# A change to a kernel

A Trainium2 kernel in raw Bass. Each change is traced through the code before it is run; then its result is given, and at the end why.

## The inputs

From the reference program:

~~~python
D_MODEL = 1024
BATCH = 1
SEQ = 256
DEPTH = 2
CHUNK = 64
HEAD_DIM = 64
N_Q_HEADS = 8
N_KV_HEADS = 2
ATTN_WIDTH = N_Q_HEADS * HEAD_DIM
KV_WIDTH = N_KV_HEADS * HEAD_DIM
WINDOW = 128
WINDOW_CHUNKS = WINDOW // CHUNK
ROPE_DIM = HEAD_DIM // 4
ROPE_THETA = 500000.0
CONV_WIDTH = D_MODEL // 2
CONV_KERNEL = 31
SSM_WIDTH = D_MODEL // 2
SSM_GROUP = 16
SSM_GROUPS = SSM_WIDTH // SSM_GROUP
SSM_STATE = 64
N_BRANCH = 3
D_FF = -(-8 * D_MODEL // (3 * 256)) * 256
EPS = 1e-6
DT_MIN = 1e-3
DT_MAX = 1e-1
NEG_INF = -1e30
OFF_K = ATTN_WIDTH
OFF_V = OFF_K + KV_WIDTH
OFF_CA = OFF_V + KV_WIDTH
OFF_CB = OFF_CA + CONV_WIDTH
OFF_SU = OFF_CB + CONV_WIDTH
OFF_G = OFF_SU + SSM_WIDTH
IN_WIDTH = OFF_G + N_BRANCH * D_MODEL
kernel_name = "hybrid_swa_conformer_s5_adaln_trunk"
~~~

The reference program's inputs, by name, type and shape:

~~~text
x: float32 [1, 256, 1024]
c: float32 [1, 1024]
positions: int32 [1, 256]
w_mod: float32 [2, 1024, 6144]
b_mod: float32 [2, 6144]
norm1_g: float32 [2, 1024]
w_in: float32 [2, 1024, 5376]
attn_sinks: float32 [2, 8]
w_attn_o: float32 [2, 512, 1024]
conv_dw_w: float32 [2, 31, 512]
conv_dw_b: float32 [2, 512]
conv_ln_g: float32 [2, 512]
conv_ln_b: float32 [2, 512]
conv_pw_w: float32 [2, 512, 1024]
ssm_a_re: float32 [2, 32, 64]
ssm_a_im: float32 [2, 32, 64]
ssm_log_dt: float32 [2, 32]
ssm_b_re: float32 [2, 32, 64, 16]
ssm_b_im: float32 [2, 32, 64, 16]
ssm_c_re: float32 [2, 32, 16, 64]
ssm_c_im: float32 [2, 32, 16, 64]
ssm_d: float32 [2, 512]
ssm_glu_a: float32 [2, 512, 1024]
ssm_glu_b: float32 [2, 512, 1024]
w_out: float32 [2, 1024, 1024]
norm2_g: float32 [2, 1024]
w_ffn_in: float32 [2, 1024, 5632]
w_ffn_out: float32 [2, 2816, 1024]
final_norm_g: float32 [1024]
~~~

## The kernel

This version passes the check below. Parts that the changes do not touch are left out, as marked.

~~~python
from contextlib import ExitStack
import numpy as np
import concourse.bass as bass
from concourse import mybir
ALU = mybir.AluOpType
ACT = mybir.ActivationFunctionType
F32 = mybir.dt.float32
F32R = mybir.dt.float32r
I32 = mybir.dt.int32
AX_X = mybir.AxisListType.X
P = 128
D = 1024
T = 256
DEPTH = 2
DK = D // P
HEAD = 64
NQ = 8
# ... lines 18 to 20 left out
TAPS = 31
PAD = TAPS - 1
CW = 512
CT = CW // P
ST = 16
GROUP = 16
# ... lines 27 to 39 left out
C2 = float(np.float32(np.round((TWO_PI - C1) * 2**22) / 2**22))
C3 = float(np.float32(TWO_PI - C1 - C2))
# ... lines 42 to 50 stand in the diff
        names += [("fg", n), ("fu", n)]
        if n:
            names += [("fo", n - 1)]
    return names + [("fo", FK // 2 - 1)]
NAMES = block_names()
NB = len(NAMES)
AT = {name: i for i, name in enumerate(NAMES)}
N_UNITS = {"ao": 2, "cp": 2, "gla": 2, "glb": 2}
UNIT0 = [sum(N_UNITS.get(NAMES[j][0], 1) for j in range(i)) for i in range(NB + 1)]
# ... lines 60 to 85 stand in the diff
def mod_ends_at(l, i):
    return [3 * m[0] + m[1] for m in mods_at(l, i) if m[2] == DK - 1] if i >= 0 else []
def used(mi):
    return (mi // NB) * UNITS + UNIT0[mi % NB + 1]
def plan_loads():
    items = [("mod", 0, 0, k) for k in range(DK)]
# ... lines 92 to 95 left out
    count, slot_of, landed, after = [0] * N_RAW, {}, {}, {}
    owner = [None] * N_RAW
    for n, item in enumerate(items):
# ... lines 99 to 119 left out
def trunk(nc, A, out):
    with ExitStack() as ctx:
        def sb(name, shape, dt=F32):
            return ctx.enter_context(nc.sbuf_tensor(name, shape, dt))
        def sem(name):
            return ctx.enter_context(nc.semaphore(name))
        bank = [ctx.enter_context(nc.psum_tensor(f"bank{n}", [P, 512], F32)) for n in range(8)]
        b_mod, b_y = bank[2], bank[3]
        b_bu = [bank[4], bank[5]]
        b_s, b_t = bank[6], bank[7]
# ... lines 130 to 142 left out
        prod = [sb(f"prod{n}", [P, 4, T]) for n in range(2)]
# ... lines 144 to 146 left out
        yc = sb("yc", [P, CT, T])
        qT = h[:, 0:4, :]
        kT = sb("kT", [P, T])
        vv = sb("vv", [P, 3, P])
        rtmp = m[:, 0:2, :]
        pr = h[:, 4:6, :].rearrange("p a b -> p (a b)").rearrange("p (t k) -> p t k", t=4)
        pT = h[:, 6:8, :].rearrange("p a b -> p (a b)").rearrange("p (t k) -> p t k", t=4)
        tmp = sb("tmp", [P, 2, T])
        rinv = sb("rinv", [P, T])
        vT = mean = rinv
        modrow = sb("modrow", [P, 512])
        cosr = sb("cosr", [P, T])
        sinr = sb("sinr", [P, T])
        iota = sb("iota", [P, T])
        ident = sb("ident", [P, P])
        ones = sb("ones", [P, P])
        rot = sb("rot", [P, P])
        consts = sb("consts", [P, 16])
        rows = prod[1][:, 0, 0:P]
        ldt = sb("ldt", [ST, 2])
        ldtr = prod[1][0:ST, 0, P:2 * P]
        taps = prod[0][0:TAPS, 0:2, :].rearrange("p a b -> p (a b)")
# ... lines 169 to 171 left out
        sink = sb("sink", [P, DEPTH, NQ])
# ... lines 173 to 175 left out
        cact = sb("cact", [P, DK])
        cact32 = sb("cact32", [P, DK, 32])
        small = sb("small", [P, 24, ST])
        bn = yc[:, 0:2, :].rearrange("p a (s i) -> p a s i", i=GROUP)
        cn = yc[:, 2:4, :].rearrange("p a (s n) -> p a s n", n=HEAD)
# ... lines 181 to 192 left out
        posi = modrow[:, 0:T].bitcast(I32)
        s_const, s_const2, s_bc, s_x = sem("const_landed"), sem("late_const_landed"), sem("bc_landed"), sem("x_landed")
        s_rows = [sem(f"rows_landed{l}") for l in range(DEPTH)]
# ... lines 196 to 198 left out
        s_dve, s_act = sem("dve_step"), sem("act_step")
        s_out = sem("out_stored")
        ldt_spread, vec_tr, vec_cp, x_tr, x_cp, silu_c, c_ready = (
            sem(n) for n in "ldt_spread vec_tr vec_cp x_tr x_cp silu_c c_ready".split())
        mod_row, mod_tr, mod_ready = (
            sem(n) for n in "mod_row mod_tr mod_ready".split())
        sq_ready, stat_ready, rms_ready, h_ready, hhi_ready, hlo_ready = (
            sem(n) for n in "sq_ready stat_ready rms_ready h_ready hhi_ready hlo_ready".split())
# ... lines 207 to 209 left out
        qk_ready, rot_ready, rope_ready, vt_ready, v_ready = (
            sem(n) for n in "qk_ready rot_ready rope_ready vt_ready v_ready".split())
# ... lines 212 to 215 left out
        gate_ready, ao_read, cp_read, glsig_ready, gl_read, gl_done = (
            sem(n) for n in "gate_ready ao_read cp_read glsig_ready gl_read gl_done".split())
# ... lines 218 to 221 left out
        rope_ang, rope_sin, rope_tab, tab_ang, tab_sin, tab_ready = (
            sem(n) for n in "rope_ang rope_sin rope_tab tab_ang tab_sin tab_ready".split())
        fin_ready, fin_tr, fin_cp = (
            sem(n) for n in "fin_ready fin_tr fin_cp".split())
        w_in, w_ffn_in = A["w_in"], A["w_ffn_in"]
# ... lines 227 to 253 stand in the diff
                k4 = dst.rearrange("p (k n) -> p k n", k=4)
                if kind in ("su", "ca", "cb", "ga", "gc", "gs", "kv"):
# ... lines 256 to 266 left out
                if kind == "wo":
                    return [(k8, by_k(A["w_out"], l)[:, :, n * BC:(n + 1) * BC])]
                if kind in ("fg", "fu"):
# ... lines 270 to 287 stand in the diff
                    sp.wait_ge(s_lo[e], LO_NO[(was[1], was[2])] + 1)
                elif was:
                    sp.wait_ge(s_modused, MOD_NO[was] + 1)
                dst = raw[SLOT[item]][:, :]
                if item[0] == "mod":
# ... lines 293 to 303 stand in the diff
            sp.wait_ge(s_out, 32)
        @block.tensor
        def _(pe):
            mm = nc.tensor.matmul
# ... lines 308 to 327 left out
            def mod_block(l, ng, k):
                item = ("mod", l, ng, k)
                pe.wait_ge(s_land[SLOT[item]], LANDED[item])
                if MOD_NO[item] == 0:
# ... lines 332 to 337 stand in the diff
                last.then_inc(s_modused, 1)
            def mod_columns(n):
# ... lines 340 to 343 left out
            def mean_square(n):
                if n == 0:
                    pe.wait_ge(s_const2, 16 * 5)
# ... lines 347 to 372 left out
            def ssm_out(l, pair):
# ... lines 374 to 379 left out
                for c, w in enumerate((0, 2, 2, 1)):
                    for t in (2 * pair, 2 * pair + 1):
                        r = 32 * (t % 4)
                        half = (t // 4) % 2
                        last = mm(b_y[r:r + 32, half * T:(half + 1) * T], cl[:, w, t // 4, r:r + 32], prod[t % 2][:, c, :],
# ... lines 385 to 403 stand in the diff
                j, g = divmod(r, 2)
                p = slice(g * HEAD, (g + 1) * HEAD)
                if r == 0:
                    pe.wait_ge(rope_ready, 3 * l + 3)
# ... lines 408 to 441 left out
            def conv_stat(l, n):
                if n == 0:
                    pe.wait_ge(at_lo, 4 * (l + 1))
                pe.wait_ge(conv_ready if n == 0 else csq_ready, l + 1)
                src = yc[:, :, :] if n == 0 else uc[:, :, 0:T]
                for c in range(CT):
                    last = mm(b_t[:, n * T:(n + 1) * T], ones[:, :], src[:, c, :], start=(c == 0), stop=(c == CT - 1), skip_group_check=True)
                last.then_inc(csum_ready if n == 0 else cvar_ready, 1)
            def bc_transposes(l, n):
# ... lines 451 to 458 left out
                for c in range(CT):
# ... lines 460 to 466 stand in the diff
                pe.wait_ge(s_lo[lo_engine(i)], LO_NO[(l, i)] + 1)
# ... lines 468 to 478 left out
                elif kind in ("ao", "cp", "gla", "glb"):
                    if n == 0 and kind != "gla":
                        pe.wait_ge({"ao": at_lo, "cp": c_lo, "glb": ys_lo}[kind], {"ao": 4 * (l + 1), "cp": l + 1, "glb": l + 1}[kind])
                    for half in range(2):
                        o = unit_bank(l, i, half)
                        for c in range(2):
                            cols = slice((2 * half + c) * P, (2 * half + c + 1) * P)
                            for k in range(4):
# ... lines 487 to 493 stand in the diff
                    if n == 0:
                        pe.wait_ge(cstd_ready, l + 1)
                    for c in range(DK):
# ... lines 497 to 500 left out
                                         n == 0 and k == 0 and c % 2 == 0, n == NF - 1 and k == 1)
# ... lines 502 to 508 stand in the diff
                    for c in range(2):
                        for k in range(DK):
# ... lines 511 to 572 stand in the diff
                for k in range(DK):
# ... lines 574 to 590 left out
        def _(act):
            step = Steps(s_act)
            fn = nc.scalar.activation
            def halves(ap):
                return ap.rearrange("p (c t) -> p c t", c=2)
# ... lines 596 to 622 left out
            def mix_hi(l, c):
                act.wait_ge(h_ready, H_PER_LAYER * l + H0["wo"] + c + 1)
                fn(hhi[:, 2 * c:2 * c + 2, :], h[:, 2 * c:2 * c + 2, :], ACT.Copy).then_inc(hhi_ready, 1)
            def mod_copy(n):
                act.wait_ge(s_modused, DK * (n + 1))
                if n:
# ... lines 629 to 634 stand in the diff
                act.wait_ge(prep_arg, l + 1)
                fn(small[:, 6, :], small[:, 5, :], ACT.Sin)
                fn(small[:, 7, :], small[:, 5, :], ACT.Sin, scale=0.5).then_inc(prep_sin, 1)
            def bc_copy(l, n):
                act.wait_ge(bc_tr, 4 * l + n + 1)
                src = b_y[:, :].rearrange("p (c s) -> p c s", c=CT)
                if n < 2:
                    fn(bl[:, n], src, ACT.Copy).then_inc(bc_cp, 1)
# ... lines 643 to 647 left out
            def table(l, n):
                q = slice(4 * n, 4 * n + 4)
                act.wait_ge(tab_ang, 4 * l + n + 1)
                fn(stab[:, q, :], m[:, :, :], ACT.Sin, scale=2 * PI_LOW)
                fn(ctab[:, q, :], m[:, :, :], ACT.Sin, scale=PI_LOW).then_inc(tab_sin, 1)
            def softmax_exp(l, r):
                n = 4 * l + r
                act.wait_ge(mx_ready, n + 1)
                if n:
                    act.wait_ge(pt_ready, n)
                for t in range(4):
                    fn(pr[:, t, :], b_s[:, t * KEYS:(t + 1) * KEYS], ACT.Exp, bias=nmx[:, t:t + 1], scale=HEAD ** -0.5, accum_out=den[:, t:t + 1])
                fn(esink[:, :], esink[:, :], ACT.Exp).then_inc(ex_ready, 1)
            def probs_copy(l, r):
                act.wait_ge(pt_ready, 4 * l + r + 1)
                fn(pT[:, :, :], b_t[:, :].rearrange("p (t q) -> p t q", t=4), ACT.Copy).then_inc(pt_copied, 1)
            def att_hi(l, r):
                j, g = divmod(r, 2)
                p = slice(g * HEAD, (g + 1) * HEAD)
                act.wait_ge(pv_ready, 4 * l + r + 1)
                fn(bhi[p, :, j * P:(j + 1) * P], b_t[p, :].rearrange("p (t q) -> p t q", t=4), ACT.Copy).then_inc(at_hi, 1)
            def conv_mean(l):
                act.wait_ge(csum_ready, l + 1)
                fn(mean[:, :], b_t[:, 0:T], ACT.Copy, scale=1.0 / CW).then_inc(mean_ready, 1)
                act.wait_ge(cent_ready, l + 1)
                fn(uc[:, :, 0:T], yc[:, :, :], ACT.Square).then_inc(csq_ready, 1)
# ... lines 674 to 683 left out
            def ssm_hi(l):
                act.wait_ge(y_used, 2 * (l + 1))
                act.wait_ge(s_unit, used(l * NB + AT[("cp", 1)]))
                fn(bhi[:, :, :], ys[:, :, :], ACT.Copy).then_inc(ys_hi, 1)
            def post(l, i):
# ... lines 689 to 707 left out
                elif kind == "glb":
                    for half in range(2):
# ... lines 710 to 712 left out
                        fn(prod[half][:, 0:2, :], halves(b), ACT.Sigmoid).then_inc(glsig_ready, 1)
                elif kind == "fg":
# ... lines 715 to 718 left out
                    fn(gate[:, a:a + 2, :], halves(b), ACT.Silu).then_inc(silu_ready, 1)
                elif kind == "fu":
                    act.wait_ge(act_ready, l * NF + n + 1)
                    if n >= 2:
# ... lines 723 to 771 stand in the diff
                    if NAMES[i][0] == "gla":
# ... lines 773 to 786 left out
        def _(dve):
            step = Steps(s_dve)
            V = nc.vector
            def then(ins):
                dve.wait_ge(s_dve, step(ins))
            def bcast(ap, n):
                return ap.rearrange("p (a o) -> p a o", o=1).to_broadcast([ap.shape[0], ap.shape[1], n])
            def rows4(ap, n):
                return ap.rearrange("p (o t) -> p o t", o=1).to_broadcast([P, n, T])
            def halves(ap):
                return ap.rearrange("p (c t) -> p c t", c=2)
# ... lines 798 to 808 left out
            def reduce_angle(dst, src, k):
                then(V.tensor_scalar(k, src, 1.0 / TWO_PI, ROUND, ALU.mult, ALU.add))
                then(V.tensor_scalar(k, k, ROUND, None, ALU.subtract))
                then(V.scalar_tensor_tensor(out=dst, in0=k, scalar=-C1, in1=src, op0=ALU.mult, op1=ALU.add))
                then(V.scalar_tensor_tensor(out=dst, in0=k, scalar=-C2, in1=dst, op0=ALU.mult, op1=ALU.add))
                then(V.scalar_tensor_tensor(out=dst, in0=k, scalar=-C3, in1=dst, op0=ALU.mult, op1=ALU.add))
                return V.tensor_scalar(dst, dst, PI_LOW, -PI_LOW, ALU.min, ALU.max)
# ... lines 816 to 846 left out
            def bc_source(l, n):
# ... lines 848 to 863 left out
                else:
# ... lines 865 to 867 left out
                    for g in range(2):
                        last = V.tensor_scalar(csrc[:, :, g * HEAD:(g + 1) * HEAD], cn[:, n - 2], consts[:, 4 + g:5 + g], None, ALU.mult)
                last.then_inc(bc_src, 1)
            def table(l, n):
                k = prod[0][:, :, :]
                if l or n:
                    dve.wait_ge(tab_sin, 4 * l + n)
                then(V.tensor_tensor(m[:, :, :], rows4(iota[:, :], 4), bcast(small[:, 9, 4 * n:4 * n + 4], T), ALU.mult))
                then(V.tensor_scalar(k, m[:, :, :], ROUND, None, ALU.add))
                then(V.tensor_scalar(k, k, ROUND, None, ALU.subtract))
                V.tensor_tensor(m[:, :, :], m[:, :, :], k, ALU.subtract).then_inc(tab_ang, 1)
            def table_cos(l, n):
                q = slice(4 * n, 4 * n + 4)
                dve.wait_ge(tab_sin, 4 * l + n + 1)
                then(V.tensor_tensor(ctab[:, q, :], ctab[:, q, :], ctab[:, q, :], ALU.mult))
                then(V.tensor_scalar(ctab[:, q, :], ctab[:, q, :], -2.0, 1.0, ALU.mult, ALU.add))
# ... lines 884 to 900 left out
            def norm(l, kind, n, s, shift):
                norm_root(n)
                h0 = H_PER_LAYER * l + H0[kind]
                for k in range(DK + 2):
# ... lines 905 to 907 left out
                    if k >= 2:
                        j = k - 2
                        dve.wait_ge(hhi_ready, h0 + j + 1)
                        V.scalar_tensor_tensor(out=hlo[:, j, :], in0=h[:, j, :], scalar=modv[:, shift + j:shift + j + 1], in1=hhi[:, j, :].bitcast(F32),
                                               op0=ALU.add, op1=ALU.subtract).then_inc(hlo_ready, 1)
            def mix_lo(l, c):
# ... lines 914 to 931 stand in the diff
                sk = sink[:, l, 4 * g:4 * g + 4]
                b = b_s[:, :].rearrange("p (t k) -> p t k", t=4)
# ... lines 934 to 940 left out
            def softmax_norm(l, r):
                dve.wait_ge(ex_ready, 4 * l + r + 1)
                then(V.tensor_tensor(den[:, :], den[:, :], esink[:, :], ALU.add))
                then(V.reciprocal(rden[:, :], den[:, :]))
                V.tensor_tensor(pr[:, :, :], pr[:, :, :], bcast(rden[:, :], KEYS), ALU.mult).then_inc(pr_ready, 1)
            def att_lo(l, r):
                j, g = divmod(r, 2)
                p = slice(g * HEAD, (g + 1) * HEAD)
                dve.wait_ge(at_hi, 4 * l + r + 1)
                V.tensor_tensor(blo[p, :, j * P:(j + 1) * P], b_t[p, :].rearrange("p (t q) -> p t q", t=4),
                                bhi[p, :, j * P:(j + 1) * P].bitcast(F32), ALU.subtract).then_inc(at_lo, 1)
# ... lines 952 to 972 left out
            def ssm_y(l, half):
                n = 2 * l + half
                dve.wait_ge(y_ready, 8 * (n + 1))
                for c in range(2):
                    k = 2 * half + c
                    last = V.scalar_tensor_tensor(out=ys[:, k, :], in0=u_ssm[:, k, :], scalar=vec[l][:, R_D + k:R_D + k + 1],
# ... lines 979 to 985 stand in the diff
                            last = V.tensor_scalar(yc[:, c, :], uc[:, c, 0:T], w, vec[l][:, R_DWB + c:R_DWB + c + 1], ALU.mult, ALU.add)
                        else:
                            dve.wait_ge(s_dve, step.n - 1)
# ... lines 989 to 993 left out
            def conv_center(l):
                dve.wait_ge(mean_ready, l + 1)
                V.tensor_tensor(yc[:, :, :], yc[:, :, :], rows4(mean[:, :], 4), ALU.subtract).then_inc(cent_ready, 1)
            def conv_norm(l):
                dve.wait_ge(cstd_ready, l + 1)
                then(V.reciprocal(mean[:, :], mean[:, :]))
                V.tensor_tensor(yc[:, :, :], yc[:, :, :], rows4(mean[:, :], 4), ALU.mult).then_inc(cnorm_ready, 1)
                dve.wait_ge(c_hi, l + 1)
                V.tensor_tensor(blo[:, :, :], yc[:, :, :], bhi[:, :, :].bitcast(F32), ALU.subtract).then_inc(c_lo, 1)
            def ssm_lo(l):
                dve.wait_ge(ys_hi, l + 1)
                V.tensor_tensor(blo[:, :, :], ys[:, :, :], bhi[:, :, :].bitcast(F32), ALU.subtract).then_inc(ys_lo, 1)
            def post(l, i):
# ... lines 1007 to 1049 left out
                elif kind == "fo" and n == NF - 1:
                    for k in range(DK):
                        if k % 2 == 0:
                            if k < DK - 2:
                                dve.wait_ge(ffn_sum, 3 * l + k // 2 + 1)
                            else:
                                dve.wait_ge(s_unit, used(l * NB + i))
                        last = V.scalar_tensor_tensor(out=x[:, k, :], in0=bank[4 + k // 2][:, (k % 2) * T:(k % 2 + 1) * T],
# ... lines 1058 to 1123 stand in the diff
                    post(l, i)
                    if NAMES[i] == ("wo", 3):
                        norm(l, "fg", 2 * l + 1, scale2, M_SH2)
                if l + 1 < DEPTH:
                    norm(l + 1, "su", 2 * l + 2, scale1, M_SH1)
# ... lines 1129 to 1145 left out
    rot = np.zeros((P, P), np.float32)
# ... lines 1147 to 1150 left out
    iota = np.broadcast_to(np.arange(T, dtype=np.float32), (P, T))
# ... lines 1152 to 1158 left out
    A = {n: nc.dram_tensor(f"in_{n}", a.shape, mybir.dt.from_np(a.dtype), kind="ExternalInput").ap() for n, a in arrays.items()}
# ... lines 1160 to 1163 left out
~~~

## The check

Each version is built for the chip and then run in the instruction-level simulator with its race detector on. The run must end, and the outputs must be finite and agree with the reference within bounds. A version can fail by a data race, a semaphore race, a deadlock, NaN or inf, wrong values, a read of memory that it has not written, or a refusal by the build. The simulator fills memory that was never written with NaN and refuses most reads of bytes that still belong to an earlier tile.

## Change 1, to the kernel above

~~~diff
--- before.py
+++ after.py
@@ -42,9 +42,9 @@
 R_BMOD, R_N1, R_N2, R_DWB, R_LNG, R_LNB, R_D, R_ARE, R_AIM, R_FIN, R_C = 0, 48, 56, 64, 68, 72, 76, 80, 96, 112, 120
 M_SH1, M_SC1, M_G1, M_SH2, M_SC2, M_G2 = 0, 8, 16, 24, 32, 40
 def block_names():
-    names = [("su", 0), ("su", 1), ("q", 0), ("q", 1), ("kv", 0), ("cb", 0), ("ca", 0), ("cb", 1), ("ca", 1)]
+    names = [("su", 0), ("q", 0), ("q", 1), ("kv", 0), ("cb", 0), ("ca", 0), ("cb", 1), ("ca", 1)]
     names += [("ga", n) for n in range(4)] + [("ao", 0), ("ao", 1)]
-    names += [("gc", n) for n in range(4)] + [("cp", 0), ("cp", 1)]
+    names += [("gc", 0), ("gc", 1), ("gc", 2), ("su", 1), ("gc", 3), ("cp", 0), ("cp", 1)]
     names += [("gs", n) for n in range(4)] + [("glb", 0), ("gla", 0), ("glb", 1), ("gla", 1)]
     names += [("wo", n) for n in range(4)]
     for n in range(FK // 2):
@@ -60,26 +60,32 @@
 BANK0 = [sum(N_UNITS.get(NAMES[j][0], 1) for j in range(i) if NAMES[j][0] != "fo") for i in range(NB + 1)]
 UNITS, BANKS = UNIT0[NB], BANK0[NB]
 NF = FK // 2
-SSM_PAIRS = [2, 4, 6, 8, 17, 19, 21, 23]
-SSM_IN_AT = {i: n for n, i in enumerate(SSM_PAIRS)}
-SSM_OUT_AT = {i + 2: n for n, i in enumerate(SSM_PAIRS)}
-SSM_AT = {i + c: 2 * n + c for n, i in enumerate(SSM_PAIRS) for c in range(2)}
 H_PER_LAYER, H0 = 2 * DK + 4, {"su": 0, "wo": DK, "fg": DK + 4}
-ROPE_AT = AT[("cb", 0)] + 1
-ATTN_AT = {7: 0, 8: 1, 9: 2, 10: 3}
-CONV_AT = {9 + n: (n // 4, n % 4) for n in range(8)}
-CONV_NORM_AT = 17
-MOD_AT = {5 + n: (1, n) for n in range(DK)} | {14 + n: (2, n) for n in range(DK)}
-NEXT_MOD_AT = {AT[("fg", 1)] + 3 * n: (0, n) for n in range(DK)}
+SSM_PAIRS = [2, 6, 10, 14, 36, 39, 42, 45]
+SSM_IN_AT = {t: n for n, t in enumerate(SSM_PAIRS)}
+SSM_OUT_AT = {t + 4: n for n, t in enumerate(SSM_PAIRS)}
+SSM_AT = {t + 2 * c: 2 * n + c for n, t in enumerate(SSM_PAIRS) for c in range(2)}
+SSM_Y_AT = {SSM_PAIRS[4 * n + 3] + 4: n for n in range(2)}
+SSM_SPLIT_AT = SSM_PAIRS[7] + 4
+ROPE_Q_AT, ROPE_K_AT = 8, 9
+SCORES_AT = {11 + 3 * r: r for r in range(4)}
+PROBS_AT = {t + 2: r for t, r in SCORES_AT.items()}
+ATTEND_AT = {t + 3: r for t, r in SCORES_AT.items()}
+CONV_AT = {18 + n: divmod(n, 8) for n in range(16)}
+CONV_MEAN_AT, CONV_VAR_AT = 34, 36
+MOD_AT = {5 + n: (1, n) for n in range(DK)} | {15 + n: (2, n) for n in range(DK)}
 PREP_AT = AT[("fg", 1)]
-BC_AT = {PREP_AT + 1 + 2 * n: n for n in range(4)}
-TABLE_AT = {AT[("fg", 5 + n)]: n for n in range(4)}
-FIRST_TABLE_AT = {0: 2, 1: 3}
+NEXT_MOD_AT = {PREP_AT + 3 * n: (0, n) for n in range(DK)}
+BC_AT = {PREP_AT + 1 + 3 * n: n for n in range(4)}
+BC_TR_AT = {i + 2: n for i, n in BC_AT.items()}
+TABLE_AT = {PREP_AT + 13 + 4 * n: n for n in range(4)}
+FIRST_TABLE_AT = {2: 1, 5: 2, 8: 3}
 N_LOADS = {"q": 4, "ao": 2}
 N_RAW, N_HI, N_LO = 4, 3, 2
 AHEAD = 2
+LO_POOL = (3, 26)
 def lo_engine(i):
-    return "pool" if NAMES[i][0] not in ("wo", "fg", "fu", "fo") else "dve"
+    return "pool" if LO_POOL[0] <= i < LO_POOL[1] else "dve"
 def mods_at(l, i):
     found = [(l, *MOD_AT[i])] if i in MOD_AT else []
     return found + ([(l + 1, *NEXT_MOD_AT[i])] if i in NEXT_MOD_AT and l + 1 < DEPTH else [])
@@ -227,27 +233,36 @@
         def by_k(w, l):
             return w[l].rearrange("(k p) n -> p k n", p=P)
         block = ctx.enter_context(nc.Block())
+        def small_vectors(eng, l):
+            if l:
+                eng.wait_ge(vec_tr, 1)
+            for r0, n, name in ((R_BMOD, 48, "b_mod"), (R_N1, 8, "norm1_g"), (R_N2, 8, "norm2_g"), (R_DWB, 4, "conv_dw_b"),
+                                (R_LNG, 4, "conv_ln_g"), (R_LNB, 4, "conv_ln_b"), (R_D, 4, "ssm_d")):
+                eng.dma_start(rows[r0:r0 + n, :], A[name][l].rearrange("(r c) -> r c", c=P)).then_inc(s_rows[l], 16)
+            for r0, name in ((R_ARE, "ssm_a_re"), (R_AIM, "ssm_a_im")):
+                eng.dma_start(rows[r0:r0 + ST, :], A[name][l].rearrange("(s g) n -> s (g n)", g=2)).then_inc(s_rows[l], 16)
+            eng.dma_start(rows[R_FIN:R_FIN + DK, :], A["final_norm_g"].rearrange("(r c) -> r c", c=P)).then_inc(s_rows[l], 16)
+            eng.dma_start(rows[R_C:R_C + DK, :], A["c"].rearrange("b (r c) -> (b r) c", c=P)).then_inc(s_rows[l], 16)
+            eng.dma_start(ldt[:, :], A["ssm_log_dt"][l].rearrange("(s g) -> s g", g=2)).then_inc(s_rows[l], 16)
+            eng.dma_start(taps, A["conv_dw_w"][l]).then_inc(s_rows[l], 16)
+        def b_and_c(eng, l):
+            for c, name in enumerate(("ssm_b_re", "ssm_b_im")):
+                eng.dma_start(bn[:, c], A[name][l].rearrange("g n i -> (g n) i").rearrange("(s p) i -> p s i", p=P)).then_inc(s_bc, 16)
+            for c, name in enumerate(("ssm_c_re", "ssm_c_im")):
+                eng.dma_start(cn[:, c], A[name][l].rearrange("g o n -> (g o) n").rearrange("(s p) n -> p s n", p=P)).then_inc(s_bc, 16)
+        def load_x(eng):
+            for j in range(2):
+                eng.dma_start(h[:, 4 * j:4 * j + 4, :].rearrange("p a b -> p (a b)"), A["x"][0, j * P:(j + 1) * P, :]).then_inc(s_x, 16)
+        def late_constants(eng):
+            eng.dma_start(ones[:, :], A["c_ones"]).then_inc(s_const2, 16)
+            eng.dma_start(rot[:, :], A["c_rot"]).then_inc(s_const2, 16)
+            eng.dma_start(iota[:, :], A["c_iota"]).then_inc(s_const2, 16)
+            eng.dma_start(posi, A["positions"].to_broadcast([P, T])).then_inc(s_const2, 16)
+            eng.dma_start(sink[:, :, :], A["attn_sinks"].rearrange("(o l) q -> o l q", o=1).to_broadcast([P, DEPTH, NQ])).then_inc(s_const2, 16)
         @block.sync
         def _(sp):
             sp.dma_start(ident[:, :], A["c_ident"]).then_inc(s_const, 16)
             sp.dma_start(consts[:, :], A["c_small"]).then_inc(s_const, 16)
-            def small_vectors(l):
-                if l:
-                    sp.wait_ge(vec_tr, 1)
-                for r0, n, name in ((R_BMOD, 48, "b_mod"), (R_N1, 8, "norm1_g"), (R_N2, 8, "norm2_g"), (R_DWB, 4, "conv_dw_b"),
-                                    (R_LNG, 4, "conv_ln_g"), (R_LNB, 4, "conv_ln_b"), (R_D, 4, "ssm_d")):
-                    sp.dma_start(rows[r0:r0 + n, :], A[name][l].rearrange("(r c) -> r c", c=P)).then_inc(s_rows[l], 16)
-                for r0, name in ((R_ARE, "ssm_a_re"), (R_AIM, "ssm_a_im")):
-                    sp.dma_start(rows[r0:r0 + ST, :], A[name][l].rearrange("(s g) n -> s (g n)", g=2)).then_inc(s_rows[l], 16)
-                sp.dma_start(rows[R_FIN:R_FIN + DK, :], A["final_norm_g"].rearrange("(r c) -> r c", c=P)).then_inc(s_rows[l], 16)
-                sp.dma_start(rows[R_C:R_C + DK, :], A["c"].rearrange("b (r c) -> (b r) c", c=P)).then_inc(s_rows[l], 16)
-                sp.dma_start(ldt[:, :], A["ssm_log_dt"][l].rearrange("(s g) -> s g", g=2)).then_inc(s_rows[l], 16)
-                sp.dma_start(taps, A["conv_dw_w"][l]).then_inc(s_rows[l], 16)
-            def b_and_c(l):
-                for c, name in enumerate(("ssm_b_re", "ssm_b_im")):
-                    sp.dma_start(bn[:, c], A[name][l].rearrange("g n i -> (g n) i").rearrange("(s p) i -> p s i", p=P)).then_inc(s_bc, 16)
-                for c, name in enumerate(("ssm_c_re", "ssm_c_im")):
-                    sp.dma_start(cn[:, c], A[name][l].rearrange("g o n -> (g o) n").rearrange("(s p) n -> p s n", p=P)).then_inc(s_bc, 16)
             def main(l, i, dst):
                 kind, n = NAMES[i]
                 k8 = dst.rearrange("p (k n) -> p k n", k=DK)
@@ -270,18 +285,7 @@
                     c0 = n * BC + (DFF if kind == "fu" else 0)
                     return [(k8, by_k(w_ffn_in, l)[:, :, c0:c0 + BC])]
                 return [(dst.rearrange("p (k n) -> p k n", k=2), by_k(A["w_ffn_out"], l)[:, 2 * n:2 * n + 2, :])]
-            small_vectors(0)
             for n, item in enumerate(ITEMS):
-                if n == 2:
-                    for j in range(2):
-                        sp.dma_start(h[:, 4 * j:4 * j + 4, :].rearrange("p a b -> p (a b)"), A["x"][0, j * P:(j + 1) * P, :]).then_inc(s_x, 16)
-                    b_and_c(0)
-                    sp.dma_start(ones[:, :], A["c_ones"]).then_inc(s_const2, 16)
-                    sp.dma_start(rot[:, :], A["c_rot"]).then_inc(s_const2, 16)
-                    sp.dma_start(iota[:, :], A["c_iota"]).then_inc(s_const2, 16)
-                    sp.dma_start(posi, A["positions"].to_broadcast([P, T])).then_inc(s_const2, 16)
-                    sp.dma_start(sink[:, :, :], A["attn_sinks"].rearrange("(o l) q -> o l q", o=1).to_broadcast([P, DEPTH, NQ])).then_inc(s_const2, 16)
-                    small_vectors(1)
                 was = AFTER[item]
                 if was and was[0] == "main":
                     e = lo_engine(was[2])
@@ -293,11 +297,14 @@
                     _, l, ng, k = item
                     sp.dma_start(dst, A["w_mod"][l, k * P:(k + 1) * P, ng * MODC:(ng + 1) * MODC]).then_inc(s_land[SLOT[item]], 16)
                 else:
+                    if item[1:] == (0, PREP_AT) and DEPTH > 1:
+                        sp.wait_ge(gl_read, 4)
+                        small_vectors(sp, 1)
                     for d, src in main(item[1], item[2], dst):
                         sp.dma_start(d, src).then_inc(s_land[SLOT[item]], 16)
                     if item[1] == 0 and DEPTH > 1 and item[2] == AT[("wo", 0)]:
                         sp.wait_ge(bc_src, 4)
-                        b_and_c(1)
+                        b_and_c(sp, 1)
             for j in range(2):
                 sp.wait_ge(fin_cp, 2 * j + 2)
                 sp.dma_start(out[0, j * P:(j + 1) * P, :], h[:, 4 * j:4 * j + 4, :].rearrange("p a b -> p (a b)")).then_inc(s_out, 16)
@@ -332,6 +339,10 @@
                     pe.wait_ge(c_ready, 1)
                 elif k == 0:
                     pe.wait_ge(mod_ready, MOD_NO[item] // DK)
+                    if ng == 0:
+                        pe.wait_ge(vec_cp, l + 1)
+                    if ng == 1:
+                        pe.wait_ge(v_ready, l + 1)
                 for q in range(4):
                     last = mm(b_mod[32 * q:32 * q + 32, :], cact32[:, k, :], raw[SLOT[item]][:, q * 512:(q + 1) * 512],
                               start=(k == 0), stop=(k == DK - 1), skip_group_check=True)
@@ -385,19 +396,18 @@
                                   start=(c == 0), stop=(c == 3), skip_group_check=True)
                         if c == 3:
                             last.then_inc(y_ready, 1)
-            def rotate(l):
-                pe.wait_ge(qk_ready, 3 * l + 3)
-                for c in range(3):
-                    o = (b_s, b_t, b_s)[c]
-                    if c == 2:
-                        pe.wait_ge(rope_ready, 3 * l + 1)
-                    for j in range(2 if c < 2 else 1):
-                        src = qT[:, 2 * c + j, :] if c < 2 else kT[:, :]
-                        last = mm(o[:, j * T:(j + 1) * T], rot[:, :], src, start=(j == 0), stop=True, skip_group_check=True)
-                    last.then_inc(rot_ready, 1)
-                pe.wait_ge(rope_ready, 3 * l + 2)
+            def rotate(l, c):
+                pe.wait_ge(qk_ready, 3 * l + c + 1)
+                if c == 2:
+                    pe.wait_ge(rope_ready, 3 * l + 1)
+                o = (b_s, b_t, b_s)[c]
+                for j in range(2 if c < 2 else 1):
+                    src = qT[:, 2 * c + j, :] if c < 2 else kT[:, :]
+                    last = mm(o[:, j * T:(j + 1) * T], rot[:, :], src, start=(j == 0), stop=True, skip_group_check=True)
+                last.then_inc(rot_ready, 1)
+            def v_transposes(l):
                 for c, t0 in enumerate((0, CHUNK, P)):
-                    last = nc.tensor.transpose(b_t[:, c * P:(c + 1) * P], vT[:, t0:t0 + P], ident[:, :])
+                    last = nc.tensor.transpose(b_mod[:, c * P:(c + 1) * P], vT[:, t0:t0 + P], ident[:, :])
                 last.then_inc(vt_ready, 1)
             def scores(l, r):
                 n = 4 * l + r
@@ -460,7 +470,7 @@
                     src = bsrc[:, 4 * c:4 * c + 4, :].rearrange("p a b -> p (a b)") if n < 2 else csrc[:, c, :]
                     last = nc.tensor.transpose(b_y[:, c * P:(c + 1) * P], src, ident[:, :])
                 last.then_inc(bc_tr, 1)
-            def main_block(l, i, mid):
+            def main_block(l, i, middle):
                 kind, n = NAMES[i]
                 mi = l * NB + i
                 W, V = whi[mi % N_HI], wlo[mi % N_LO]
@@ -487,7 +497,7 @@
                                 last = hi_lo(o[:, c * T:(c + 1) * T], w4[0][:, k, cols], w4[1][:, k, cols], bhi[:, k, :], blo[:, k, :], k == 0, k == 3)
                         last.then_inc(s_unit, 1)
                         if half == 0:
-                            mid()
+                            middle()
                 elif kind == "fo":
                     w2 = [w[:, :].rearrange("p (k n) -> p k n", k=2) for w in (W, V)]
                     pe.wait_ge(act_lo, l * NF + n + 1)
@@ -502,7 +512,7 @@
                         if n == NF - 1 and c % 2 and c < DK - 1:
                             last.then_inc(ffn_sum, 1)
                         if c == 3:
-                            mid()
+                            middle()
                     last.then_inc(s_unit, 1)
                 else:
                     o = unit_bank(l, i)
@@ -511,62 +521,69 @@
                             st = [w[:, k, c * P:(c + 1) * P] for w in w8]
                             last = hi_lo(o[:, c * T:(c + 1) * T], st[0], st[1], hhi[:, k, :], hlo[:, k, :], k == 0, k == DK - 1)
                         if c == 0:
-                            mid()
+                            middle()
                     last.then_inc(s_unit, 1)
-            pe.wait_ge(s_const, 32)
-            for l in range(DEPTH):
+            def small_columns(l):
                 pe.wait_ge(s_rows[l], 16 * N_ROWS)
                 pe.wait_ge(ldt_spread, l + 1)
                 if l:
-                    pe.wait_ge(vec_cp, l)
+                    pe.wait_ge(mod_ready, 3 * l)
                 nc.tensor.transpose(b_mod[:, 0:P], rows, ident[:, :])
                 nc.tensor.transpose(b_mod[:, P:P + ST], ldtr, ident[0:ST, 0:ST])
                 for c in range(CT):
                     last = nc.tensor.transpose(b_mod[:, 256 + c * 32:256 + c * 32 + TAPS], taps[:, c * P:(c + 1) * P], ident[0:TAPS, 0:TAPS])
                 last.then_inc(vec_tr, 1)
-                if l == 0:
-                    pe.wait_ge(s_x, 32)
-                    for k in range(DK):
-                        for j in range(2):
-                            last = nc.tensor.transpose(bank[4 + k // 2][:, (k % 2) * T + j * P:(k % 2) * T + (j + 1) * P],
-                                                       h[:, 4 * j + k // 2, (k % 2) * P:(k % 2 + 1) * P], ident[:, :])
-                        if k % 2:
-                            last.then_inc(x_tr, 1)
-            pe.wait_ge(vec_cp, DEPTH)
+            def side(l, t):
+                if t == ROPE_Q_AT:
+                    rotate(l, 0)
+                    rotate(l, 1)
+                if t == ROPE_K_AT:
+                    rotate(l, 2)
+                    v_transposes(l)
+                if t in PROBS_AT:
+                    probs_t(l, PROBS_AT[t])
+                if t in ATTEND_AT:
+                    attend(l, ATTEND_AT[t])
+                if t in SCORES_AT:
+                    scores(l, SCORES_AT[t])
+                if t in SSM_OUT_AT:
+                    ssm_out(l, SSM_OUT_AT[t])
+                if t in SSM_IN_AT:
+                    ssm_in(l, SSM_IN_AT[t])
+                if t in (CONV_MEAN_AT, CONV_VAR_AT):
+                    conv_stat(l, int(t == CONV_VAR_AT))
+            pe.wait_ge(s_const, 32)
+            small_columns(0)
+            pe.wait_ge(s_x, 32)
+            pe.wait_ge(vec_cp, 1)
+            for k in range(DK):
+                for j in range(2):
+                    last = nc.tensor.transpose(bank[4 + k // 2][:, (k % 2) * T + j * P:(k % 2) * T + (j + 1) * P],
+                                               h[:, 4 * j + k // 2, (k % 2) * P:(k % 2 + 1) * P], ident[:, :])
+                if k % 2:
+                    last.then_inc(x_tr, 1)
             mean_square(0)
             for k in range(DK):
-                mod_block(0, 0, k)
                 if k >= 4:
                     bc_transposes(0, k - 4)
+                mod_block(0, 0, k)
             mod_columns(0)
             spread(0)
             for l in range(DEPTH):
                 for i in range(NB):
-                    for n in mod_ends_at(l, i - 1):
+                    for n in mod_ends_at(l, i - 2):
                         mod_columns(n)
                     for m3 in mods_at(l, i):
                         mod_block(*m3)
-                    if i == ROPE_AT:
-                        rotate(l)
-                    if i - 1 in ATTN_AT:
-                        probs_t(l, ATTN_AT[i - 1])
-                    if i in ATTN_AT:
-                        scores(l, ATTN_AT[i])
-                    if i in SSM_OUT_AT:
-                        ssm_out(l, SSM_OUT_AT[i])
-                    if i in SSM_IN_AT:
-                        ssm_in(l, SSM_IN_AT[i])
-                    if i in (CONV_NORM_AT, CONV_NORM_AT + 1):
-                        conv_stat(l, i - CONV_NORM_AT)
-                    if l + 1 < DEPTH and i - 1 in BC_AT:
-                        bc_transposes(l + 1, BC_AT[i - 1])
+                    side(l, 2 * i)
+                    if i == PREP_AT - 1 and l + 1 < DEPTH:
+                        small_columns(l + 1)
+                    if l + 1 < DEPTH and i in BC_TR_AT:
+                        bc_transposes(l + 1, BC_TR_AT[i])
                     if NAMES[i] == ("fg", 0):
                         mean_square(2 * l + 1)
                         spread(2 * l + 1)
-                    def mid():
-                        if i - 1 in ATTN_AT:
-                            attend(l, ATTN_AT[i - 1])
-                    main_block(l, i, mid)
+                    main_block(l, i, lambda: side(l, 2 * i + 1))
                 mean_square(2 * l + 2)
                 spread(2 * l + 2)
             for j in range(2):
@@ -629,6 +646,7 @@
                     act.wait_ge(mod_tr, n)
                 fn(modrow[:, :], b_mod[:, :], ACT.Copy).then_inc(mod_row, 1)
             def prep(l):
+                act.wait_ge(vec_cp, l + 1)
                 fn(small[:, 0, :], ldv[l][:, :], ACT.Exp).then_inc(prep_exp, 1)
                 act.wait_ge(prep_ang, l + 1)
                 fn(small[:, 3, :], small[:, 2, :], ACT.Exp).then_inc(prep_mag, 1)
@@ -723,49 +741,55 @@
                         act.wait_ge(s_unit, used(l * NB + AT[("fo", n - 2)]))
                     a = 2 * (n % 2)
                     fn(bhi[:, a:a + 2, :], gate[:, a:a + 2, :], ACT.Copy).then_inc(act_hi, 1)
+            def side(l, t):
+                if t in PROBS_AT:
+                    probs_copy(l, PROBS_AT[t])
+                if t in ATTEND_AT:
+                    att_hi(l, ATTEND_AT[t])
+                if t in SCORES_AT:
+                    softmax_exp(l, SCORES_AT[t])
+                if t == CONV_MEAN_AT:
+                    conv_mean(l)
+                if t == CONV_VAR_AT:
+                    conv_silu(l)
+                if t == SSM_SPLIT_AT:
+                    ssm_hi(l)
+            small_vectors(act, 0)
+            load_x(act)
+            b_and_c(act, 0)
+            late_constants(act)
             act.wait_ge(vec_cp, 1)
             fn(cact[:, :], vec[0][:, R_C:R_C + DK], ACT.Silu).then_inc(silu_c, 1)
+            prep(0)
             for n in range(4):
                 act.wait_ge(x_tr, n + 1)
                 fn(x[:, 2 * n:2 * n + 2, :], halves(bank[4 + n][:, :]), ACT.Copy).then_inc(x_cp, 1)
-            act.wait_ge(s_const2, 16 * 5)
             norm(0)
-            prep(0)
+            table(0, 0)
             for n in range(4):
                 bc_copy(0, n)
-            act.wait_ge(rope_ang, 1)
-            fn(sinr[:, :], tmp[:, 0, :], ACT.Sin)
-            fn(cosr[:, :], tmp[:, 0, :], ACT.Sin, scale=0.5).then_inc(rope_sin, 1)
-            for n in range(2):
-                table(0, n)
-            mod_copy(0)
             for mi in range(AHEAD):
                 hi(mi)
+            mod_copy(0)
             norm_hi(0, "su", M_SH1)
             for l in range(DEPTH):
                 for i in range(NB):
                     hi(l * NB + i + AHEAD)
                     for n in mod_ends_at(l, i):
                         mod_copy(n)
-                    if i - 1 in ATTN_AT:
-                        probs_copy(l, ATTN_AT[i - 1])
-                    if i in ATTN_AT:
-                        softmax_exp(l, ATTN_AT[i])
-                    if i - 1 in ATTN_AT:
-                        att_hi(l, ATTN_AT[i - 1])
-                    if i == CONV_NORM_AT:
-                        conv_mean(l)
-                    if i == CONV_NORM_AT + 1:
-                        conv_silu(l)
-                    if i == AT[("glb", 0)]:
-                        ssm_hi(l)
+                    side(l, 2 * i)
+                    side(l, 2 * i + 1)
                     if l + 1 < DEPTH:
                         if i == PREP_AT:
                             prep(l + 1)
-                        if i - 1 in BC_AT:
-                            bc_copy(l + 1, BC_AT[i - 1])
+                        if i in BC_TR_AT:
+                            bc_copy(l + 1, BC_TR_AT[i])
                         if i in TABLE_AT:
                             table(l + 1, TABLE_AT[i])
+                    if (l, i) == (0, 1):
+                        act.wait_ge(rope_ang, 1)
+                        fn(sinr[:, :], tmp[:, 0, :], ACT.Sin)
+                        fn(cosr[:, :], tmp[:, 0, :], ACT.Sin, scale=0.5).then_inc(rope_sin, 1)
                     if l == 0 and i in FIRST_TABLE_AT:
                         table(0, FIRST_TABLE_AT[i])
                     post(l, i)
@@ -914,18 +938,18 @@
                 dve.wait_ge(hhi_ready, H_PER_LAYER * l + H0["wo"] + c + 1)
                 q = slice(2 * c, 2 * c + 2)
                 V.tensor_tensor(hlo[:, q, :], h[:, q, :], hhi[:, q, :].bitcast(F32), ALU.subtract).then_inc(hlo_ready, 1)
-            def rope(l):
-                for c in range(3):
-                    dve.wait_ge(rot_ready, 3 * l + c + 1)
-                    w = 2 if c < 2 else 1
-                    src = halves((b_s, b_t, b_s)[c][:, :])[:, 0:w, :]
-                    q = qT[:, 2 * c:2 * c + 2, :] if c < 2 else kT[:, :].rearrange("p (o t) -> p o t", o=1)
-                    step(V.tensor_tensor(rtmp[:, 0:w, :], src, rows4(sinr[:, :], w), ALU.mult))
-                    then(V.tensor_tensor(q, q, rows4(cosr[:, :], w), ALU.mult))
-                    V.tensor_tensor(q, q, rtmp[:, 0:w, :], ALU.add).then_inc(rope_ready, 1)
-                    dve.wait_ge(rope_ready, 3 * l + c + 1)
+            def rope(l, c):
+                dve.wait_ge(rot_ready, 3 * l + c + 1)
+                w = 2 if c < 2 else 1
+                src = halves((b_s, b_t, b_s)[c][:, :])[:, 0:w, :]
+                q = qT[:, 2 * c:2 * c + 2, :] if c < 2 else kT[:, :].rearrange("p (o t) -> p o t", o=1)
+                step(V.tensor_tensor(rtmp[:, 0:w, :], src, rows4(sinr[:, :], w), ALU.mult))
+                then(V.tensor_tensor(q, q, rows4(cosr[:, :], w), ALU.mult))
+                V.tensor_tensor(q, q, rtmp[:, 0:w, :], ALU.add).then_inc(rope_ready, 1)
+                dve.wait_ge(rope_ready, 3 * l + c + 1)
+            def v_copy(l):
                 dve.wait_ge(vt_ready, l + 1)
-                V.tensor_copy(vv[:, :, :], b_t[:, 0:3 * P].rearrange("p (c d) -> p c d", c=3)).then_inc(v_ready, 1)
+                V.tensor_copy(vv[:, :, :], b_mod[:, 0:3 * P].rearrange("p (c d) -> p c d", c=3)).then_inc(v_ready, 1)
             def softmax_max(l, r):
                 n = 4 * l + r
                 j, g = divmod(r, 2)
@@ -979,7 +1003,7 @@
                                                   in1=b_y[:, c * T:(c + 1) * T], op0=ALU.mult, op1=ALU.add)
                 last.then_inc(y_used, 1)
             def conv(l, pair, seg):
-                for k in range(8 * seg, min(8 * seg + 8, TAPS)):
+                for k in range(4 * seg, min(4 * seg + 4, TAPS)):
                     for c in (2 * pair, 2 * pair + 1):
                         w = tapv[l][:, c, k:k + 1]
                         if k == 0:
@@ -1058,66 +1082,78 @@
                                                       scalar=modv[:, M_G2 + k:M_G2 + k + 1], in1=x[:, k, :], op0=ALU.mult, op1=ALU.add)
                         if k % 2:
                             last.then_inc(x_next, 1)
-            for l in range(DEPTH):
+            def small_vectors_in(l):
                 dve.wait_ge(s_rows[l], 16 * N_ROWS)
                 V.tensor_copy(ldtr.rearrange("s (g n) -> s g n", g=2), bcast(ldt[:, :], HEAD)).then_inc(ldt_spread, 1)
                 dve.wait_ge(vec_tr, l + 1)
                 V.tensor_copy(vec[l][:, :], b_mod[:, 0:P])
                 V.tensor_copy(ldv[l][:, :], b_mod[:, P:P + ST])
                 V.tensor_copy(tapv[l][:, :, :], b_mod[:, 256:384].rearrange("p (c k) -> p c k", c=CT)[:, :, 0:TAPS]).then_inc(vec_cp, 1)
-                if l == 0:
-                    dve.wait_ge(silu_c, 1)
-                    V.tensor_copy(cact32[:, :, :], bcast(cact[:, :], 32)).then_inc(c_ready, 1)
+            def side(l, t):
+                if t == ROPE_Q_AT:
+                    rope(l, 0)
+                    rope(l, 1)
+                if t == ROPE_K_AT:
+                    rope(l, 2)
+                    v_copy(l)
+                if t - 1 in SCORES_AT:
+                    softmax_norm(l, SCORES_AT[t - 1])
+                if t in ATTEND_AT:
+                    att_lo(l, ATTEND_AT[t])
+                if t in SCORES_AT:
+                    softmax_max(l, SCORES_AT[t])
+                if t in SSM_Y_AT:
+                    ssm_y(l, SSM_Y_AT[t])
+                if t == SSM_SPLIT_AT:
+                    ssm_lo(l)
+                if t == CONV_MEAN_AT:
+                    conv_center(l)
+                if t in SSM_AT:
+                    ssm(l, SSM_AT[t])
+                if t in CONV_AT:
+                    conv(l, *CONV_AT[t])
+                if t == CONV_VAR_AT:
+                    conv_norm(l)
+            small_vectors_in(0)
+            dve.wait_ge(silu_c, 1)
+            V.tensor_copy(cact32[:, :, :], bcast(cact[:, :], 32)).then_inc(c_ready, 1)
             prep(0)
+            dve.wait_ge(s_const2, 16 * 5)
+            then(V.tensor_copy(tmp[:, 1, :], posi))
+            table(0, 0)
+            table_cos(0, 0)
             for n in range(4):
                 bc_source(0, n)
-            dve.wait_ge(s_const2, 16 * 5)
-            then(V.tensor_copy(tmp[:, 1, :], posi))
-            then(V.tensor_scalar(tmp[:, 1, :], tmp[:, 1, :], consts[:, 6:7], None, ALU.mult))
-            reduce_angle(tmp[:, 0, :], tmp[:, 1, :], rtmp[:, 0, :]).then_inc(rope_ang, 1)
-            dve.wait_ge(rope_sin, 1)
-            then(V.tensor_tensor(cosr[:, :], cosr[:, :], cosr[:, :], ALU.mult))
-            then(V.tensor_scalar(cosr[:, :], cosr[:, :], -2.0, 1.0, ALU.mult, ALU.add))
-            for n in range(2):
-                table(0, n)
-                table_cos(0, n)
+            for mi in range(AHEAD):
+                lo(mi)
             mod_vectors(0, 0)
             norm(0, "su", 0, scale1, M_SH1)
             for l in range(DEPTH):
                 for i in range(NB):
                     lo(l * NB + i + AHEAD)
-                    for n in mod_ends_at(l, i - 1):
+                    for n in mod_ends_at(l, i - 2):
                         mod_vectors(*divmod(n, 3))
-                    if i == AT[("cb", 0)]:
+                    if i == 1:
                         then(V.memset(uc[:, :, 0:PAD], 0.0))
-                    if i == ROPE_AT:
-                        rope(l)
-                    if i in ATTN_AT:
-                        softmax_max(l, ATTN_AT[i])
-                    if i in SSM_OUT_AT and SSM_OUT_AT[i] % 4 == 3:
-                        ssm_y(l, SSM_OUT_AT[i] // 4)
-                    if i - 1 in ATTN_AT:
-                        att_lo(l, ATTN_AT[i - 1])
-                    if i in SSM_AT:
-                        ssm(l, SSM_AT[i])
-                    if i in ATTN_AT:
-                        softmax_norm(l, ATTN_AT[i])
-                    if i in CONV_AT:
-                        conv(l, *CONV_AT[i])
-                    if i == CONV_NORM_AT:
-                        conv_center(l)
-                    if i == CONV_NORM_AT + 1:
-                        conv_norm(l)
-                    if i == AT[("glb", 0)]:
-                        ssm_lo(l)
+                    side(l, 2 * i)
+                    side(l, 2 * i + 1)
+                    if (l, i) == (0, 1):
+                        then(V.tensor_scalar(tmp[:, 1, :], tmp[:, 1, :], consts[:, 6:7], None, ALU.mult))
+                        reduce_angle(tmp[:, 0, :], tmp[:, 1, :], rtmp[:, 0, :]).then_inc(rope_ang, 1)
+                        dve.wait_ge(rope_sin, 1)
+                        then(V.tensor_tensor(cosr[:, :], cosr[:, :], cosr[:, :], ALU.mult))
+                        then(V.tensor_scalar(cosr[:, :], cosr[:, :], -2.0, 1.0, ALU.mult, ALU.add))
                     if l + 1 < DEPTH:
+                        if i == PREP_AT - 1:
+                            small_vectors_in(l + 1)
                         if i == PREP_AT:
                             prep(l + 1)
                         if i in BC_AT:
                             bc_source(l + 1, BC_AT[i])
                         if i in TABLE_AT:
                             table(l + 1, TABLE_AT[i])
-                            table_cos(l + 1, TABLE_AT[i])
+                        if i - 1 in TABLE_AT:
+                            table_cos(l + 1, TABLE_AT[i - 1])
                     if l == 0 and i in FIRST_TABLE_AT:
                         table(0, FIRST_TABLE_AT[i])
                         table_cos(0, FIRST_TABLE_AT[i])
~~~

### Trace

1. The hunks in order.
 - Names: `su 1` moves from index 1 to 17, and the blocks between shift.
 - Schedules: side work is now keyed by half-blocks `t`. New tables include `SSM_AT`, `SSM_OUT_AT`, `CONV_AT`, `FIRST_TABLE_AT = {2: 1, 5: 2, 8: 3}` and `LO_POOL`.
 - Loads: the small ones become helpers. Layer 0 is issued by ACT, and layer 1's `rows` and `taps` by SP at `PREP_AT`.
 - `mod_block`: new waits on `vec_cp` and `v_ready`.
 - `rotate` is split, and V transposes move from `b_t` to `b_mod`.
 - `mid` becomes `middle`, and `small_columns(l)` waits `mod_ready`.
 - PE, ACT and DVE main loops call `side(l, 2*i)` and `side(l, 2*i+1)`.
 - The prologues are reordered. Rope tables are built at `(0, 1)`, and DVE conv segments shrink to 4 taps.

2. Indices. su0=0, q=1,2, kv=3, cb0=4, ca0=5, cb1=6, ca1=7, ga=8..11, ao=12,13, gc0..2=14..16, su1=17, gc3=18, cp=19,20, gs=21..24, glb0=25, gla0=26, glb1=27, gla1=28, wo=29..32, fg0=33, fu0=34, fg1=35. D_FF is 2816, NF is 11, and NB is 33+22+11=66. `PREP_AT` is 35, `NEXT_MOD_AT` covers 35..56, and `BC_TR_AT` is 38,41,44,47. `TABLE_AT` is 48,52,56,60, so every table and its `table_cos` (last at 61) fits in the block list.

3. Conv. `CONV_AT` gives `divmod(n, 8)` for n=0..15 at t=18..33. With `range(4*seg, min(4*seg+4, TAPS))`, seg 7 covers taps 28..30, so all 31 taps run for both pairs. ca1 is block 7 (t=14), before t=18. The mean follows at t=34. The count closes.

4. `b_mod`. Can V transposes at t=9 (block 4) meet mod data? `mod_block(l,1,0)` is at block 5 and waits `pe.wait_ge(v_ready, l + 1)`, raised by the copy out of `b_mod`. Group (l,0) was consumed by DVE's `mod_vectors` (prologue, or block 58 of layer 0). `rotate(l, 2)` waits `rope_ready` at `3*l + 1`, raised by a DVE instruction whose predecessors in `rope` were waited. That side closes as far as printed, since the inside of `mod_vectors` is left out. The group ending at block 12 has columns at 14 and the next group starts at 15 behind `mod_ready`. Closed.

5. `small_columns(1)` at block 34 waits `mod_ready` 3. Groups (0,0), (0,1), (0,2) end with `mod_vectors` at prologue, 14 and 24, so 3 is reachable. The next mod group (1,0) at 35 waits `vec_cp` 2, raised by `small_vectors_in(1)` at DVE block 34. SP loads layer 1's rows after `gl_read` 4 as it reaches item `(0, 35)`. The gate blocks end at 28, so no cycle shows in printed lines.

6. Prologue cycle test. ACT: `prep(0)`, x copies, `norm(0)`, `table(0, 0)`, `bc_copy`. DVE: `prep(0)`, `table(0,0)`, `table_cos`, then `bc_source`. PE: x transposes, `mean_square(0)`, mod blocks with `bc_transposes` from k=4. ACT's table needs DVE's `tab_ang`, already issued. `bc_transposes` needs `bc_src`, which follows `table_cos`, which follows ACT's `tab_sin`. PE's `mean_square` comes earlier in its own order. No cycle appears. The float positions held in `tmp[:, 1, :]` now survive across `norm(0, ...)` until `(0, 1)`. The norm's inner lines are left out, so that stays undecided.

7. Scratch of `table`. `k = prod[0][:, :, :]` is unchanged, and its only entry wait is `dve.wait_ge(tab_sin, 4 * l + n)`. Its two `tensor_scalar` writes cover all four rows of `prod[0]`. Formerly layer 0's calls were in the prologue and at blocks 0 and 1, and the first SSM tile came at block 2. Now they fall in the prologue and at blocks 2, 5 and 8. Is `prod[0]` holding live products then?

8. SSM timetable. `SSM_PAIRS = [2, 6, 10, 14, ...]`, so `SSM_AT` is t=2→0, 4→1, 6→2, 8→3, 10→4, 12→5, 14→6, 16→7. `SSM_OUT_AT` is t=6→0, 10→1, 14→2, 18→3. The reader is printed: `for t in (2 * pair, 2 * pair + 1)` with `prod[t % 2][:, c, :]`, c over all four. Tile 0 is read from `prod[0]`, tile 1 from `prod[1]`. The body of DVE `ssm` is left out, but `side` calls it only at those t, so tile 0's products must be written at t=2 or the reader has nothing.

9. First trip on DVE, layer 0.
 - Block 1: `side(0, 2)` runs `ssm(0, 0)`, filling `prod[0]`.
 - Block 2: `side(0, 4)` runs `ssm(0, 1)`, filling `prod[1]`. After both sides, `i in FIRST_TABLE_AT` is true and `table(0, 1)` runs. Its wait is `tab_sin >= 1`, met in the prologue by ACT's `table(0, 0)`. It then writes `prod[0]`.
 - PE issues `ssm_out(0, 0)` in `side(0, 6)`, before block 3, after all of block 2's matmuls.
 Is there a wait between PE's read and DVE's write? `table` has none on `y_ready` or any PE semaphore. `table_cos` waits only `tab_sin`, from ACT. So the read of tile 0 in `prod[0]` and the table's write are unordered. A PE wait for tile 1's products is satisfied before the table starts and says nothing about the table.

10. Could ACT carry the order? ACT's `table(0, 1)` comes after DVE's scratch writes (`tab_ang`), so it cannot hold them back. The Trainium skill states that engines run in parallel and synchronize only through semaphores, and that unsynced access to the same memory is a hazard. The suspicion stands.

11. Middle trip: block 5 runs `ssm(0, 4)` at t=10 into `prod[0]`, then `table(0, 2)` overwrites it. `ssm_out` for pair 2 is at t=14. Last trip: tile 6 is written at t=14 (block 7), and `table(0, 3)` at block 8 overwrites it before t=18. All three repeat the pattern. Layer 1's tables at 48..60 of layer 0 come after `ssm_out` at t=49 (block 24) and the gate use of `prod`, so those are clear.

12. `m` and rope. `rtmp = m[:, 0:2, :]` is written at block 4. The table at block 2 ended with `table_cos`, which waited ACT's reads of `m`. Rope angles at `(0, 1)` follow `table_cos(0, 0)`. Closed.

13. Weighing. The collision of `table(0, 1)` with `ssm_out(0, 0)` on `prod[0]` is in the program order of two engines with no semaphore between them. It would also spoil the SSM sums, but the race detector should meet the unordered write and read first. Wrong values are the second candidate. The unseen use of `tmp` ranks below. The forecast is a data race on `prod[0]`.

Verdict before the run: it fails with a data race (chance of passing: 4 in 100).

### Result

The version failed with a data race.

~~~text
RaceCondition: Single-core race (core 0)
WRITE(prod0) without proper synchronization with prior op READ(prod0) which is PE instruction #240, but this WRITE is only synchronized with PE instructions through #143.
Prior Instruction I-737 :  PE Matmult wait:S[h_ready]>=8 out=[dt.float32@bank3_set:[[512, 32], [1, 256]]] in=[dt.float32@prod0_set:[[1024, 128], [1, 256]], dt.float32@cl_set:[[1536, 128], [1, 32]]] start_tensor_calc=True stop_tensor_calc=False tile_size=(128, 32) tile_position=(0, 0) 
Current Instruction I-9400 : DVE TensorScalarPtr wait:S[dve_step]>=57 out=[dt.float32@prod0_set:[[1024, 128], [1, 1024]]] in=[dt.float32@m_set:[[1024, 128], [1, 1024]], 12582912] op0=AluOpType.add reverse0=False op1=AluOpType.bypass reverse1=False apply_transpose=False is_tensor_scalar_addr=False is_scalar_tensor_tensor=False is_tensor_tensor_scan=False negate_second_output=False  update:S[dve_step]++1
~~~

## Trying a fix

Step 9 found it: DVE I-9400, adding 12582912 into `prod0`, is ordered only through PE #143, before reader #240 (I-737). `table` needs dead scratch; its own `ctab` rows qualify, ACT overwriting them only after `tab_ang`. This also mends blocks 5 and 8.

~~~diff
--- before.py
+++ after.py
@@ -894,5 +894,5 @@
                 last.then_inc(bc_src, 1)
             def table(l, n):
-                k = prod[0][:, :, :]
+                k = ctab[:, 4 * n:4 * n + 4, :]
                 if l or n:
                     dve.wait_ge(tab_sin, 4 * l + n)
~~~

The scratch has the same four rows of T and leaves `prod[0]` to the SSM tiles. ACT fills those `ctab` rows only after the subtract raises `tab_ang`; in layer 1 the old table was last needed before block 48. No space or semaphore count changes. The risks are a hidden alias of `ctab`, and the positions kept in `tmp[:, 1, :]` across `norm` and `ssm(0, 0)`, whose bodies are left out. Chance of passing: 77 in 100.

The patched version deadlocked.

~~~text
DeadlockException: Deadlock detected!
simulate(): machine quiescent with 11 timeline(s) still parked — deadlock:
  Core 0: PE waits for DVE, DVE waits for PE.
  Core 0: PE is stuck at I-2631 (EventSemaphore, just before kernel.py:531): ldt_spread (Sem118) is 1 and must be >= 2. DVE I-10153 (TensorCopy, kernel.py:1087) would add 1, but comes 1 instruction after I-10151, where DVE is stuck.
  Core 0: DVE is stuck at I-10151 (TensorTensor, kernel.py:828): unit_ready (Sem111) is 42 and must be >= 43. PE I-2687 (Matmult, kernel.py:318) would add 1, but comes 55 instructions after I-2631, where PE is stuck; 105 more instructions would add to it.
  Core 0: SP is stuck at I-205 (DMACopy, kernel.py:298): mod_weights_used (Sem112) is 24 and must be >= 25. PE I-2694 (Matmult, kernel.py:347) would add 1, but comes 60 instructions after I-2631, where PE is stuck; 23 more instructions would add to it.
[cut]
~~~

### A second try, on top of the first

The race on `prod0` no longer appears; a deadlock it hid now shows. PE's I-2631 awaits `ldt_spread` 2, from `small_vectors_in(1)` at DVE block 34. DVE's I-10151, just before that copy, awaits `unit_ready` 43. `UNIT0` gives block 34 its 35 blocks plus eight extra units: 43. The stuck TensorTensor is likely in `lo(36)`, which reuses `lo` slot 0 of block 34, since `N_LO` is 2. But PE runs `small_columns(1)` before block 34's `main_block`, so each waits for the other. The early PE call set it off. A repair must let block 34 finish first; moving the call behind `main_block` does so and still precedes block 35's `mod_block`. SP's wait for 25 follows from PE's stop; the rest is cut.

~~~diff
--- before.py
+++ after.py
@@ -577,6 +577,4 @@
                         mod_block(*m3)
                     side(l, 2 * i)
-                    if i == PREP_AT - 1 and l + 1 < DEPTH:
-                        small_columns(l + 1)
                     if l + 1 < DEPTH and i in BC_TR_AT:
                         bc_transposes(l + 1, BC_TR_AT[i])
@@ -585,4 +583,6 @@
                         spread(2 * l + 1)
                     main_block(l, i, lambda: side(l, 2 * i + 1))
+                    if i == PREP_AT - 1 and l + 1 < DEPTH:
+                        small_columns(l + 1)
                 mean_square(2 * l + 2)
                 spread(2 * l + 2)
~~~

Block 34 raises unit 43 before PE waits for `ldt_spread`, so DVE can finish its split and reach `small_vectors_in(1)`. PE then transposes, and block 35's `mod_block` still waits for `vec_cp` 2 before touching `b_mod`. Later B, C and table steps have a two-block lead or no PE wait of this kind. A further fault in layer 1, or wrong values through `tmp`, remains the main risk. Chance of passing: 76 in 100.

The patched version passed the check.

The first run shows that moving the scratch removed the reported race; the second shows that the two hunks together pass in the simulator, not on a chip. Both faults are cured without added waits. Given up: layer 1's small transposes no longer precede block 34's matmuls on PE. The body of `lo` is left out, so naming it as the stuck split was an inference, which the pass fits. The allocation of `ctab` and the body of `ssm` are left out too, so that the borrowed `ctab` rows were dead rests on the pass. The second try said that a repair must let block 34 finish first. That is too strict: putting `small_vectors_in(1)` ahead of the `lo` call in DVE's block 34 would break this cycle as well.

## Why change 1 failed

Two rules decide the case. By the Trainium skill, engines are ordered only by semaphores, so a write to scratch borrowed from a buffer that another engine reads must be ordered against those reads by semaphore waits, directly or through a chain, or the buffer must not be borrowed. Before the change, layer 0's last table ran at block 1, ahead of the first SSM tile at block 2, in DVE's own order.

The second fault follows from program order: each engine issues in its own order, so a wait closes a cycle when the instruction it needs stands behind a wait for work that the first engine issues only later. Before the change, both layers' small vectors were copied and transposed in the prologue, ahead of every block and, in DVE's order, of every `lo`, so no block's matmuls stood between them.

On a chip the rounding values could replace products before PE reads them, so harm is possible; not run.

The trace in hindsight. The forecast was right about the first fault. Steps 7 to 9 decided it: the scratch, the moved calls, and the missing PE wait. Step 8 inferred the unprinted body of `ssm` from its reader, and the result supports this. Step 5 counted `mod_ready` and the loads rightly, but its "no cycle" left out the `lo` call ahead of `small_vectors_in(1)` in DVE's block 34, and the first try's run showed a deadlock there. Its forecast named other risks and did not look for that cycle. Step 4 (inside `mod_vectors`) and step 6 (`norm` and `tmp`) leaned on left-out lines; the patched version passed with both orders kept. Step 13's wrong sums would be the same fault as the race.

To carry over. When a change moves calls that use a borrowed scratch buffer, list that buffer's writers and its readers on other engines at the new positions, and find the semaphore wait, or chain of waits, that puts each pair in the order that the data needs. When it moves a handshake, also list every wait that stands ahead of it on each engine, calls with unseen bodies included, and check that none needs work the other engine issues only after the handshake.
